# A change to a kernel

A Trainium2 kernel in Tile. Each change is traced through the code before it is run; then its result is given, and at the end why.

## The inputs

From the reference program:

~~~python
D_MODEL = 1024
BATCH = 1
SEQ = 1024
DEPTH = 1
PLE_DIM = 256
HEAD_DIM = 64
ATTN_WIDTH = D_MODEL // 2
ATTN_HEADS = ATTN_WIDTH // HEAD_DIM
SSM_WIDTH = D_MODEL - ATTN_WIDTH
SSM_GROUP = 16
SSM_GROUPS = SSM_WIDTH // SSM_GROUP
SSM_STATE = 64
MIX_WIDTH = ATTN_WIDTH + SSM_WIDTH
IN_WIDTH = 4 * ATTN_WIDTH + 2 * SSM_WIDTH
DILATED_CONFIGS = ((128, 1), (512, 4), (2048, 16))
BLOCK_Q = 128
EPS = 1e-6
DT_MIN = 1e-3
DT_MAX = 1e-1
kernel_name = "hymba_s5_longnet_hybrid"
_drawn_inputs = setup_inputs
def setup_inputs(seed: int = 0) -> dict:
    key = jax.random.key(seed)
    ks = jax.random.split(key, 24)
    f32 = jnp.float32
    nrm = lambda k, shape, scale: jax.random.normal(k, shape, f32) * scale
    x = nrm(ks[0], (BATCH, SEQ, D_MODEL), 1.0)
    p = nrm(ks[1], (DEPTH, BATCH, SEQ, PLE_DIM), 1.0)
    mix_norm = 1.0 + nrm(ks[2], (DEPTH, D_MODEL), 0.02)
    w_in = nrm(ks[3], (DEPTH, D_MODEL, IN_WIDTH), D_MODEL ** -0.5)
    q_norm = 1.0 + nrm(ks[4], (DEPTH, HEAD_DIM), 0.02)
    k_norm = 1.0 + nrm(ks[5], (DEPTH, HEAD_DIM), 0.02)
    n_idx = jnp.arange(SSM_STATE, dtype=f32)
    lambda_re = -0.5 + nrm(ks[6], (DEPTH, SSM_GROUPS, SSM_STATE), 0.01)
    lambda_im = math.pi * n_idx + nrm(ks[7], (DEPTH, SSM_GROUPS, SSM_STATE), 0.01)
    log_dt = jax.random.uniform(ks[8], (DEPTH, SSM_GROUPS), f32, math.log(DT_MIN), math.log(DT_MAX))
    b_re = nrm(ks[9], (DEPTH, SSM_GROUPS, SSM_STATE, SSM_GROUP), (2.0 * SSM_GROUP) ** -0.5)
    b_im = nrm(ks[10], (DEPTH, SSM_GROUPS, SSM_STATE, SSM_GROUP), (2.0 * SSM_GROUP) ** -0.5)
    c_re = nrm(ks[11], (DEPTH, SSM_GROUPS, SSM_GROUP, SSM_STATE), (2.0 * SSM_STATE) ** -0.5)
    c_im = nrm(ks[12], (DEPTH, SSM_GROUPS, SSM_GROUP, SSM_STATE), (2.0 * SSM_STATE) ** -0.5)
    d_skip = nrm(ks[13], (DEPTH, SSM_WIDTH), 1.0)
    w_glu = nrm(ks[14], (DEPTH, SSM_WIDTH, SSM_WIDTH), SSM_WIDTH ** -0.5)
    b_glu = nrm(ks[15], (DEPTH, SSM_WIDTH), 0.02)
    w_out = nrm(ks[16], (DEPTH, MIX_WIDTH, D_MODEL), MIX_WIDTH ** -0.5)
    ple_norm = 1.0 + nrm(ks[17], (DEPTH, D_MODEL), 0.02)
    w_ple_gate = nrm(ks[18], (DEPTH, D_MODEL, D_MODEL), D_MODEL ** -0.5)
    w_ple_proj = nrm(ks[19], (DEPTH, PLE_DIM, D_MODEL), PLE_DIM ** -0.5)
    return {"x": x, "p": p, "mix_norm": mix_norm, "w_in": w_in, "q_norm": q_norm,
            "k_norm": k_norm, "lambda_re": lambda_re, "lambda_im": lambda_im, "log_dt": log_dt,
            "b_re": b_re, "b_im": b_im, "c_re": c_re, "c_im": c_im, "d_skip": d_skip,
            "w_glu": w_glu, "b_glu": b_glu, "w_out": w_out, "ple_norm": ple_norm,
            "w_ple_gate": w_ple_gate, "w_ple_proj": w_ple_proj}
def setup_inputs(seed=0):
    import zlib
    import numpy as np
    out = dict(_drawn_inputs(seed))
    spreads = {}
    factors = {'mix_norm': 8.0,
     'q_norm': 8.0,
     'k_norm': 8.0,
     'lambda_re': 64.0,
     'lambda_im': 60.088,
     'log_dt': 60.4,
     'b_re': 64.0,
     'b_im': 64.0,
     'c_re': 64.0,
     'c_im': 64.0,
     'b_glu': 39.639,
     'ple_norm': 64.0,
     'p': 2.9,
     'w_ple_gate': 4.34,
     'w_ple_proj': 2.901}
    for name, (base, spread) in spreads.items():
        noise = np.random.default_rng([zlib.crc32(name.encode()), seed]).standard_normal(out[name].shape)
        drawn = base * np.exp(spread * noise) if base else spread * noise
        out[name] = __import__('jax').numpy.asarray(drawn.astype(out[name].dtype))
    for name, factor in factors.items():
        out[name] = (out[name] * factor).astype(out[name].dtype)
    return out
~~~

## The kernel

This version passes the check below. Parts that the changes do not touch are left out, as marked.

~~~python
import math
from contextlib import ExitStack
import numpy as np
import concourse.bass as bass
import concourse.tile as tile
from concourse import mybir
from concourse._compat import with_exitstack
F32 = mybir.dt.float32
F32R = mybir.dt.float32r
F16 = mybir.dt.float16
I32 = mybir.dt.int32
AF = mybir.ActivationFunctionType
OP = mybir.AluOpType
AX = mybir.AxisListType
BANKS = {"big": 2, "s": 3, "t": 2, "pv": 1}
# ... lines 16 to 24 stand in the diff
KT = 8
NB = 8
H = 8
G = 32
EPS = 1e-6
MAGIC = 12582912.0
PIO2 = (1.5703125, 4.837512969970703125e-4, 7.54978995489188216e-8)
LN2 = (0.693359375, -2.12194440e-4)
EXPC = (1.9875691500e-4, 1.3981999507e-3, 8.3334519073e-3, 4.1665795894e-2, 1.6666665459e-1, 5.0000001201e-1)
SINC = (-1.9515295891e-4, 8.3321608736e-3, -1.6666654611e-1)
COSC = (2.443315711809948e-5, -1.388731625493765e-3, 4.166664568298827e-2)
@with_exitstack
def hybrid_layer(ctx: ExitStack, tc: tile.TileContext, a: dict, dbg=None):
    nc = tc.nc
    V, A, Q, T = nc.vector, nc.scalar, nc.gpsimd, nc.tensor
    cp = ctx.enter_context(tc.tile_pool(name="cp", bufs=1))
    ps = ctx.enter_context(tc.tile_pool(name="ps", bufs=2, space=PSUM))
    dr = ctx.enter_context(tc.tile_pool(name="dr", bufs=1, space=DRAM))
    def bank(tag, name, shape=(P, 512)):
        return ps.tile(list(shape), F32, tag=tag, name=name, bufs=BANKS[tag])
    def const(name, shape, src):
        t = cp.tile(list(shape), F32, name=name)
        nc.sync.dma_start(t, src)
        return t
    def bcast_rows(ap, n):
        return ap.unsqueeze(0).to_broadcast([P, n])
    u_s = dr.tile([4, 8, P, P], F32, name="u_s")
    k_s = dr.tile([512, 240], F32, name="k_s")
    sg_s = dr.tile([512, S], F32, name="sg_s")
    sa_s = dr.tile([512, S], F32, name="sa_s")
    yg_s = dr.tile([512, S], F32, name="yg_s")
    h_s = dr.tile([D, S], F32, name="h_s")
    def mm3(o, lh, ll, rh, rl, first, last):
        T.matmul(o, lh, rh, start=first, stop=False)
        T.matmul(o, lh, rl, start=False, stop=False)
        T.matmul(o, ll, rh, start=False, stop=last)
    def rsqrt(pool, v, shape, tag):
        y = pool.tile(list(shape), I32, tag=tag + "y", name=tag + "y")
        t = pool.tile(list(shape), F32, tag=tag + "t", name=tag + "t")
        V.tensor_scalar(y, v.bitcast(I32), 1, None, op0=OP.logical_shift_right)
        V.tensor_scalar(y, y, -1.0, float(0x5F3759DF), op0=OP.mult, op1=OP.add)
        f = y.bitcast(F32)
        for _ in range(3):
            V.tensor_tensor(t, f, f, op=OP.mult)
            V.scalar_tensor_tensor(t, t, -0.5, v, op0=OP.mult, op1=OP.mult)
            V.scalar_tensor_tensor(f, t, 1.5, f, op0=OP.add, op1=OP.mult)
        return f
    ident = cp.tile([P, P], F32, name="ident")
# ... lines 73 to 85 stand in the diff
    def load_w_(pool, src, k, c0, tagp, gain, nbuf, norm):
        raw = rawp[0].tile([P, 512], F32, tag="wr", name=f"{tagp}r{k}_{c0}")
        nc.sync.dma_start(raw, src[k * P:(k + 1) * P, c0:c0 + 512])
        hi = pool.tile([P, 512], F32R, tag=tagp + "h", name=f"{tagp}h{k}_{c0}", bufs=nbuf)
        lo = pool.tile([P, 512], F32R, tag=tagp + "l", name=f"{tagp}l{k}_{c0}", bufs=nbuf)
        if norm is not None:
            A.activation(ev(f"fro{k}"), raw, AF.Square, scale=mixn[:, k:k + 1], accum_out=norm)
        if gain is None:
            A.activation(hi, raw, AF.Copy)
            (V if k % 2 else Q).tensor_tensor(lo, raw, hi.bitcast(F32), op=OP.subtract)
        else:
            A.activation(hi, raw, AF.Copy, scale=gain)
            V.scalar_tensor_tensor(lo, raw, gain, hi.bitcast(F32), op0=OP.mult, op1=OP.subtract)
# ... lines 99 to 110 stand in the diff
        t = bank("t", name + "c", (P, NB))
        for b in range(NB):
            for j, s_ in enumerate(parts):
                T.matmul(t[:, b:b + 1], s_[:, b * P:(b + 1) * P], ones,
                         start=j == 0, stop=j == len(parts) - 1)
        V.tensor_scalar(vcol, t, 1.0 / D, EPS, op0=OP.mult, op1=OP.add)
        r = rsqrt(cp, vcol, [P, NB], "rs")
        V.tensor_copy(out_col, r)
        for n in range(2):
            m = bank("t", f"{name}r{n}")
            for b in range(4):
                T.matmul(m[:, b * P:(b + 1) * P], out_col[:, 4 * n + b:4 * n + b + 1].to_broadcast([P, P]),
                         ident, start=True, stop=True)
            V.tensor_copy(out_row[:, n * 512:(n + 1) * 512], m)
    wu = []
    acc = [bank(("big", "big", "s", "s", "s", "pv")[j], f"u{j}") for j in range(6)]
    for k in range(KT):
        xr = xq.tile([P, S], F32, tag="xr", name=f"xr{k}", bufs=4)
        A.dma_start(xr, a["x"][k * P:(k + 1) * P, :])
        wu.append(load_w(wp, a["w_in"], k, 2048))
        if k == 0:
            nc.sync.dma_start(ident, a["ident"])
        for n in range(2):
            c = slice(n * 512, (n + 1) * 512)
            A.activation(xh[k][:, c], xr[:, c], AF.Copy, scale=mixn[:, k:k + 1])
            V.scalar_tensor_tensor(xl[k][:, c], xr[:, c], mixn[:, k:k + 1], xh[k].bitcast(F32)[:, c],
                                   op0=OP.mult, op1=OP.subtract)
        for j in range(6):
            f, n = divmod(j, 2)
            c = slice(n * 512, (n + 1) * 512)
            mm3(acc[j], wu[k][0][:, f * P:(f + 1) * P], wu[k][1][:, f * P:(f + 1) * P],
                xh[k][:, c], xl[k][:, c], k == 0, k == KT - 1)
# ... lines 143 to 147 left out
    with tc.high_priority(offset=AHEAD):
        stats(ss, "st1", rcol, rrow)
        V.tensor_tensor(rsq_, rcol, rcol, op=OP.mult)
# ... lines 151 to 155 left out
        for hf in range(2):
# ... lines 157 to 174 left out
    def tmp(shape=(P, G), dt=F32, tag=None, bufs=12):
        cnt[0] += 1
        return s1.tile(list(shape), dt, tag=tag or "tmp", name=f"tmp{cnt[0]}", bufs=bufs)
    def named(n, shape=(P, G)):
        return s1.tile(list(shape), F32, name=n)
    def tt(o, x, y, op):
        V.tensor_tensor(o, x, y, op=op)
        return o
    def ts(o, x, s, op, s2_=None, op2=None):
        if op2 is None:
            V.tensor_scalar(o, x, s, None, op0=op)
        else:
            V.tensor_scalar(o, x, s, s2_, op0=op, op1=op2)
        return o
    def stt(o, x, s, y, op, op2):
        V.scalar_tensor_tensor(o, x, s, y, op0=op, op1=op2)
        return o
# ... lines 192 to 233 left out
    ev = ts(tmp(), od, -1.0, OP.mult, 1.0, OP.add)
# ... lines 235 to 269 left out
    Q.tensor_tensor(ba, bre, bc(scr, 16), op=OP.mult)
    tt(w16, bim, bc(sci, 16), OP.mult)
    tt(ba, ba, w16, OP.subtract)
    Q.tensor_tensor(bb, bim, bc(scr, 16), op=OP.mult)
# ... lines 274 to 276 left out
    for hf, (x0, y0) in enumerate(((1.0, 0.0), (0.0, -1.0))):
# ... lines 278 to 284 left out
    def csq(ore, oim, xre, xim, norm=False):
        t = tt(tmp(), xim, xim, OP.mult)
        t2 = tt(tmp(), xre, xre, OP.mult)
        t3 = tt(tmp(), xre, xim, OP.mult)
# ... lines 289 to 312 left out
    r8 = named("r8")
# ... lines 314 to 319 left out
    ebc, ebs = p16("ebc"), p16("ebs")
    eac, eas = named("eac", (P, G, 8)), named("eas", (P, G, 8))
# ... lines 322 to 350 left out
    def ev(name, shape=(P, 512)):
        return rp.tile(list(shape), F32, tag="ev", name=name, bufs=4)
    def wa(name, shape, dt=F32):
        return rp.tile(list(shape), dt, tag="wa", name=name, bufs=2)
    def wb(name, shape, dt=F32):
        return wbp.tile(list(shape), dt, tag="wb", name=name, bufs=2)
# ... lines 357 to 368 left out
    s2 = sp.enter_context(tc.tile_pool(name="s2", bufs=2))
# ... lines 370 to 374 left out
    def q4(name, shape=(P, 4, P), tag="tt", bufs=SB[7]):
        return s2.tile(list(shape), F32, tag=tag, name=name, bufs=bufs)
# ... lines 377 to 380 left out
    def ssm_kernels(f):
        wt = s2.tile([P, 8, P], F32, tag="wt", name=f"wt{f}", bufs=SB[1])
        fr = slice(f * P, (f + 1) * P)
        gts, cps = [], []
        kp = bank("pv", f"kp{f}")
        for h2 in range(2):
            gs = slice(8 * f + 4 * h2, 8 * f + 4 * h2 + 4)
            nm = f"_{f}{h2}"
            g = q4("g" + nm, (P, 4, 8, 16), "g", SB[2])
            w = q4("gw" + nm, (P, 4, 9, 16), "cw", SB[3])
            Q.tensor_tensor(g, over_l(pa[:, gs, 0:8], 8), over_c(ba[:, gs], 8), op=OP.mult)
            tt(w[:, :, 0:8], over_l(pb[:, gs, 0:8], 8), over_c(bb[:, gs], 8), OP.mult)
            tt(g, g, w[:, :, 0:8], OP.add)
            cpw = q4("cp" + nm, (P, 4, 9, 16), "cp", SB[4])
            w = q4("cw" + nm, (P, 4, 9, 16), "cw", SB[3])
            Q.tensor_tensor(cpw, over_l(pa[:, gs], 9), over_c(cre[:, gs], 9), op=OP.mult)
            tt(w, over_l(pb[:, gs], 9), over_c(cim[:, gs], 9), OP.mult)
            tt(cpw, cpw, w, OP.add)
            cps.append(cpw)
            for j in range(4):
                A.activation(bm[h2][:, j, 16 * j:16 * j + 16], g[:, j, 0, :], AF.Copy)
            for j in range(4):
                T.matmul(kp[64 * h2:64 * h2 + 64, 0:P], bm[h2][:, j, :],
                         cpw[:, j, 0:8, :].rearrange("p l c -> p (l c)"), start=j == 0, stop=j == 3)
            gp = bank("t", "gp" + nm)
            for j in range(4):
                T.transpose(gp[:, j * P:(j + 1) * P], g[:, j].rearrange("p l c -> p (l c)"), ident)
            gt = q4("gt" + nm, (P, 4, P), "gt", SB[5])
            A.activation(gt, gp.rearrange("p (g s) -> p g s", g=4), AF.Copy)
            gts.append(gt)
        stt(kz[:, 112:128], eye16, dsk[:, f:f + 1], kp[:, 0:16], OP.mult, OP.add)
        A.activation(kz[:, 128:240], kp[:, 16:P], AF.Copy)
        nc.sync.dma_start(k_s[fr], kz)
        for jr in range(8):
# ... lines 415 to 479 stand in the diff
            yo = wb(f"yo{f}{e}", (P, 8, 4, 16))
            A.activation(yo.rearrange("p b c h -> p c b h"),
# ... lines 482 to 492 stand in the diff
        for f in range(4):
            for n in range(2):
                o = feat_tile(w, f, n, "big", f"g{c0}{f}{n}")
                gt_ = ev(f"gate{c0}{f}{n}")
                with tc.high_priority(offset=AHEAD):
# ... lines 498 to 503 stand in the diff
        o = bank("big", name)
        for k in range(KT):
# ... lines 506 to 511 stand in the diff
    w = [load_w(wp, a["w_in"], k, 1024, norm=fro[:, k:k + 1]) for k in range(KT)]
    with tc.high_priority(offset=AHEAD):
        V.tensor_reduce(sc_[:, 10:11], fro, axis=AX.X, op=OP.add)
        fp = bank("t", "fp", (P, 1))
        T.matmul(fp, ones.to_broadcast([P, P]), sc_[:, 10:11], start=True, stop=True)
        V.tensor_copy(sc_[:, 11:12], fp)
        sr = rsqrt(cp, sc_[:, 11:12], [P, 1], "vs")
        ts(sv, sr, 1024.0, OP.mult)
# ... lines 520 to 609 stand in the diff
        ygl.append(page(f"ygl{k}"))
        for n in range(2):
            c = slice(n * 512, (n + 1) * 512)
            y = ld(f"yl{k}{n}")
            nc.sync.dma_start(y, yg_s[k * P:(k + 1) * P, c])
            split(ygh[k][:, c], ygl[k][:, c], y)
    bg = const("bg", [P, 4], a["b_glu"])
    ts(bg, bg, 0.5, OP.mult)
    w = [load_w(wp, a["w_glu"], k, 0) for k in range(4)]
    for f in range(4):
# ... lines 620 to 625 stand in the diff
                    ygh[k][:, c], ygl[k][:, c], k == 0, k == 3)
            y = ld(f"ym{f}{n}")
            nc.sync.dma_start(y, yg_s[f * P:(f + 1) * P, c])
            gl = ld(f"gm{f}{n}")
            nc.sync.dma_start(gl, sg_s[f * P:(f + 1) * P, c])
            Q.tensor_tensor(y, y, gl, op=OP.mult)
# ... lines 632 to 719 stand in the diff
            for fi in range(4):
                f = sec * 4 + fi
                for n in range(2):
                    c = slice(n * 512, (n + 1) * 512)
                    xr = ev(f"xo{part}{f}{n}")
                    nc.sync.dma_start(xr, src[f * P:(f + 1) * P, c])
                    o = bank("big", f"o{part}{f}{n}")
                    for k in ks4:
                        mm3(o, w[k][0][:, fi * P:(fi + 1) * P], w[k][1][:, fi * P:(fi + 1) * P],
# ... lines 729 to 737 stand in the diff
    ss = [hp.tile([P, S], F32, name=f"ss{j}b") for j in range(2)]
    plen = hp.tile([P, KT], F32, name="plen")
    nc.sync.dma_start(plen, a["ple_norm"])
    hh_ = [hp.tile([P, S], F32R, name=f"hh{k}") for k in range(KT)]
    hl_ = [hp.tile([P, S], F32R, name=f"hl{k}") for k in range(KT)]
    def finish(f, n, c, xr):
        A.activation(hh_[f][:, c], xr, AF.Copy)
        tt(hl_[f][:, c], xr, hh_[f].bitcast(F32)[:, c], OP.subtract)
        if f < 2:
            A.activation(ss[f][:, c], xr, AF.Square)
        else:
            A.activation(xr, xr, AF.Square)
            Q.tensor_tensor(ss[f % 2][:, c], ss[f % 2][:, c], xr, op=OP.add)
    out_proj("a", (0, 1, 2, 3), h_s, 1.0, finish)
    rrow = hp.tile([P, S], F32, name="rrow2")
    stats(ss, "st2", rcol, rrow)
    ph_, pl_ = [], []
    for k in range(2):
        ph_.append(page(f"ph{k}"))
        pl_.append(page(f"pl{k}"))
        for n in range(2):
            c = slice(n * 512, (n + 1) * 512)
            pr_ = ld(f"pr{k}{n}")
            nc.sync.dma_start(pr_, a["p"][k * P:(k + 1) * P, c])
            split(ph_[k][:, c], pl_[k][:, c], pr_)
    for sec in range(2):
        w = [load_w(wp, a["w_ple_gate"], k, sec * 512, gain=plen[:, k:k + 1]) for k in range(KT)]
        wq = [load_w(hp, a["w_ple_proj"], k, sec * 512, "q", nbuf=2) for k in range(2)]
        for fi in range(4):
            f = sec * 4 + fi
            fs = slice(fi * P, (fi + 1) * P)
            for n in range(2):
                c = slice(n * 512, (n + 1) * 512)
# ... lines 771 to 795 left out
def _mask():
# ... lines 797 to 808 left out
    e2, h2 = 1 - s // 16, s % 16
# ... lines 810 to 856 left out
~~~

## The check

Each version is built for the chip and then run in the instruction-level simulator with its race detector on. The run must end, and the outputs must be finite and agree with the reference within bounds. A version can fail by a data race, a semaphore race, a deadlock, NaN or inf, wrong values, a read of memory that it has not written, or a refusal by the build. The simulator fills memory that was never written with NaN and refuses most reads of bytes that still belong to an earlier tile. Tile gives a tile its slot at its first write; tiles of one tag take their slots in the order in which the code first writes them, while other ready work may be reordered; a deadlock over slots is found when the kernel is built.

## Change 1, to the kernel above

~~~diff
--- before.py
+++ after.py
@@ -16,9 +16,12 @@
 PSUM = bass.MemoryType.PSUM
 DRAM = bass.MemoryType.DRAM
 AHEAD = 3000
-RAW = (3, 2)
+RAW = (2, 2)
+ATT = 0
+GS = 1
+OS = (3,) * 16
 PB = (2, 2, 3)
-SB = (2, 2, 1, 1, 4, 4, 2, 4)
+SB = (2, 1, 1, 1, 4, 4, 4, 6)
 P = 128
 S = 1024
 D = 1024
@@ -73,13 +76,13 @@
     wp = ctx.enter_context(tc.tile_pool(name="wp", bufs=4, side="right"))
     rp = ctx.enter_context(tc.tile_pool(name="rp", bufs=2, side="right"))
     ph1 = ExitStack()
-    wbp = ph1.enter_context(tc.tile_pool(name="wbp", bufs=2, side="right"))
     rawp = [ph1.enter_context(tc.tile_pool(name="raw1", bufs=RAW[0], side="right"))]
     xp = ph1.enter_context(tc.tile_pool(name="xp", bufs=1, side="right"))
     mixn = xp.tile([P, KT], F32, name="mixn")
     nc.sync.dma_start(mixn, a["mix_norm"])
     sp = ExitStack()
     s1 = sp.enter_context(tc.tile_pool(name="s1", bufs=1))
+    wbp = sp.enter_context(tc.tile_pool(name="wbp", bufs=2))
     def load_w(pool, src, k, c0, tagp="w", gain=None, nbuf=8, norm=None):
         with tc.high_priority(offset=AHEAD):
             return load_w_(pool, src, k, c0, tagp, gain, nbuf, norm)
@@ -99,12 +102,14 @@
         return hi, lo
     xh = [xp.tile([P, S], F32R, name=f"xh{k}") for k in range(KT)]
     xl = [xp.tile([P, S], F32R, name=f"xl{k}") for k in range(KT)]
+    rrp = ExitStack()
+    rr = rrp.enter_context(tc.tile_pool(name="rr", bufs=1, side="right"))
+    rrow = rr.tile([P, S], F32, name="rrow")
     xrp = ExitStack()
     xq = xrp.enter_context(tc.tile_pool(name="xq", bufs=1, side="right"))
     ss = [xq.tile([P, S], F32, name=f"ss{j}") for j in range(2)]
     col = cp.tile([P, 3 * NB], F32, name="col")
     rcol, rsq_, vcol = col[:, 0:NB], col[:, NB:2 * NB], col[:, 2 * NB:3 * NB]
-    rrow = xp.tile([P, S], F32, name="rrow")
     ones = cp.tile([P, 1], F32, name="ones")
     V.memset(ones, 1.0)
     def stats(parts, name, out_col, out_row):
@@ -415,65 +420,70 @@
             nc.sync.dma_start(wt[16 * jr:16 * jr + 16],
                               k_s[fr, 16 * jr:16 * jr + P].rearrange("(g c) f -> c g f", c=16))
         return gts, cps, wt
-    def ssm_states(f, gts, cps, wt):
-        fr = slice(f * P, (f + 1) * P)
+    def ssm_inputs(f):
         ut = s2.tile([P, 8, P], F32, tag="ut", name=f"ut{f}", bufs=SB[0])
         nc.sync.dma_start(ut.rearrange("p g k -> p (g k)"), u_s[f].rearrange("j (c g) k -> (j c) (g k)", g=8))
-        ygt = [wa(f"ygt{f}{e}", (P, 4, 8, 16)) for e in range(2)]
-        for h2 in range(2):
-            g0 = 8 * f + 4 * h2
-            gs = slice(g0, g0 + 4)
-            nm = f"_{f}{h2}"
-            gt, cpw, uth, wth = gts[h2], cps[h2], ut[:, 4 * h2:4 * h2 + 4], wt[:, 4 * h2:4 * h2 + 4]
-            ec, es = q4("ec" + nm, tag="e", bufs=SB[6]), q4("es" + nm, tag="e", bufs=SB[6])
-            def hi_(x):
-                return x[:, gs].unsqueeze(3).to_broadcast([P, 4, 8, 16])
-            def lo_(x):
-                return x[:, gs].unsqueeze(2).to_broadcast([P, 4, 8, 16])
-            def v4(x):
-                return x.rearrange("p g (a b) -> p g a b", b=16)
-            w = q4("ew" + nm)
-            Q.tensor_tensor(v4(ec), hi_(eac), lo_(ebc), op=OP.mult)
-            tt(v4(w), hi_(eas), lo_(ebs), OP.mult)
-            tt(ec, ec, w, OP.subtract)
-            w = q4("ex" + nm)
-            Q.tensor_tensor(v4(es), hi_(eas), lo_(ebc), op=OP.mult)
-            tt(v4(w), hi_(eac), lo_(ebs), OP.mult)
-            tt(es, es, w, OP.add)
-            vp = bank("s", "vp" + nm)
-            for j in range(4):
-                T.matmul(vp[:, j * P:(j + 1) * P], gt[:, j, :], uth[:, j, :], start=True, stop=True)
-            vp3 = vp.rearrange("p (g k) -> p g k", g=4)
-            vs = q4("vs" + nm)
-            A.activation(vs[0:64], vp3[64:128], AF.Copy)
-            A.activation(vs[64:128], vp3[0:64], AF.Copy)
-            w = q4("w" + nm)
-            tt(w, vp3, ec, OP.mult)
-            Q.tensor_tensor(vs, vs, es, op=OP.mult)
-            tt(w, w, vs, OP.add)
-            y = q4("y" + nm)
-            for j in range(4):
-                V.tensor_tensor_scan(y[:, j, :], r8[:, g0 + j:g0 + j + 1].to_broadcast([P, P]), w[:, j, :], 0.0,
-                                     op0=OP.mult, op1=OP.add)
-            ysw = q4("ysw" + nm)
-            A.activation(ysw[0:64], y[64:128], AF.Copy)
-            A.activation(ysw[64:128], y[0:64], AF.Copy)
-            xpv = q4("xpv" + nm)
-            V.memset(xpv[:, :, 0], 0.0)
-            n = P - 1
-            tt(xpv[:, :, 1:], y[:, :, 0:n], ec[:, :, 0:n], OP.mult)
-            Q.tensor_tensor(ysw, ysw, es, op=OP.mult)
-            tt(xpv[:, :, 1:], xpv[:, :, 1:], ysw[:, :, 0:n], OP.subtract)
-            yp = bank("s", "yp" + nm)
-            for j in range(4):
-                o = yp[:, j * P:(j + 1) * P]
-                T.matmul(o, uth[:, j, :], wth[:, j, :], start=True, stop=False)
-                T.matmul(o, xpv[:, j, :], cpw[:, j, 1:9, :].rearrange("p l c -> p (l c)"), start=False, stop=True)
-            for e in range(2):
-                A.activation(ygt[e][:, :, 4 * h2:4 * h2 + 4, :].rearrange("p i g c -> p g i c"),
-                             yp.rearrange("p (g i c) -> p g i c", g=4, i=8)[:, :, 4 * e:4 * e + 4], AF.Gelu)
+        return ut
+    def ssm_scan(f, h2, gts, cps, ut):
+        g0 = 8 * f + 4 * h2
+        gs = slice(g0, g0 + 4)
+        nm = f"_{f}{h2}"
+        gt, uth = gts[h2], ut[:, 4 * h2:4 * h2 + 4]
+        ec, es = q4("ec" + nm, tag="e", bufs=SB[6]), q4("es" + nm, tag="e", bufs=SB[6])
+        def hi_(x):
+            return x[:, gs].unsqueeze(3).to_broadcast([P, 4, 8, 16])
+        def lo_(x):
+            return x[:, gs].unsqueeze(2).to_broadcast([P, 4, 8, 16])
+        def v4(x):
+            return x.rearrange("p g (a b) -> p g a b", b=16)
+        w = q4("ew" + nm)
+        Q.tensor_tensor(v4(ec), hi_(eac), lo_(ebc), op=OP.mult)
+        tt(v4(w), hi_(eas), lo_(ebs), OP.mult)
+        tt(ec, ec, w, OP.subtract)
+        w = q4("ex" + nm)
+        Q.tensor_tensor(v4(es), hi_(eas), lo_(ebc), op=OP.mult)
+        tt(v4(w), hi_(eac), lo_(ebs), OP.mult)
+        tt(es, es, w, OP.add)
+        vp = bank("s", "vp" + nm)
+        for j in range(4):
+            T.matmul(vp[:, j * P:(j + 1) * P], gt[:, j, :], uth[:, j, :], start=True, stop=True)
+        vp3 = vp.rearrange("p (g k) -> p g k", g=4)
+        vs = q4("vs" + nm)
+        A.activation(vs[0:64], vp3[64:128], AF.Copy)
+        A.activation(vs[64:128], vp3[0:64], AF.Copy)
+        w = q4("w" + nm)
+        tt(w, vp3, ec, OP.mult)
+        Q.tensor_tensor(vs, vs, es, op=OP.mult)
+        tt(w, w, vs, OP.add)
+        y = q4("y" + nm)
+        for j in range(4):
+            V.tensor_tensor_scan(y[:, j, :], r8[:, g0 + j:g0 + j + 1].to_broadcast([P, P]), w[:, j, :], 0.0,
+                                 op0=OP.mult, op1=OP.add)
+        ysw = q4("ysw" + nm)
+        A.activation(ysw[0:64], y[64:128], AF.Copy)
+        A.activation(ysw[64:128], y[0:64], AF.Copy)
+        xpv = q4("xpv" + nm)
+        V.memset(xpv[:, :, 0], 0.0)
+        n = P - 1
+        tt(xpv[:, :, 1:], y[:, :, 0:n], ec[:, :, 0:n], OP.mult)
+        Q.tensor_tensor(ysw, ysw, es, op=OP.mult)
+        tt(xpv[:, :, 1:], xpv[:, :, 1:], ysw[:, :, 0:n], OP.subtract)
+        return xpv
+    def ssm_out(f, h2, xpv, ygt, cps, ut, wt):
+        cpw, nm = cps[h2], f"_{f}{h2}"
+        uth, wth = ut[:, 4 * h2:4 * h2 + 4], wt[:, 4 * h2:4 * h2 + 4]
+        yp = bank("s", "yp" + nm)
+        for j in range(4):
+            o = yp[:, j * P:(j + 1) * P]
+            T.matmul(o, uth[:, j, :], wth[:, j, :], start=True, stop=False)
+            T.matmul(o, xpv[:, j, :], cpw[:, j, 1:9, :].rearrange("p l c -> p (l c)"), start=False, stop=True)
         for e in range(2):
-            yt = bank("s", f"yt{f}{e}")
+            A.activation(ygt[e][:, :, 4 * h2:4 * h2 + 4, :].rearrange("p i g c -> p g i c"),
+                         yp.rearrange("p (g i c) -> p g i c", g=4, i=8)[:, :, 4 * e:4 * e + 4], AF.Gelu)
+    def ssm_store(f, ygt):
+        fr = slice(f * P, (f + 1) * P)
+        for e in range(2):
+            yt = bank("t", f"yt{f}{e}")
             for c in range(4):
                 T.transpose(yt[:, c * P:(c + 1) * P],
                             ygt[1 - e][:, 3 - c].rearrange("p g c -> p (g c)"), ident)
@@ -482,11 +492,20 @@
                          yt.rearrange("p (c b h) -> p c b h", c=4, b=8), AF.Copy)
             nc.sync.dma_start(
                 yg_s[fr].rearrange("p (b c e h) -> p b c e h", b=8, c=4, e=2)[:, :, :, e, :], yo)
-    ker = ssm_kernels(0)
-    for f in range(4):
-        nxt = ssm_kernels(f + 1) if f < 3 else None
-        ssm_states(f, *ker)
-        ker = nxt
+    ker, inp, xpv, ygt = {0: ssm_kernels(0)}, {0: ssm_inputs(0)}, {}, {}
+    for i in range(9):
+        f, h2 = divmod(i, 2)
+        if i < 8:
+            xpv[i] = ssm_scan(f, h2, *ker[f][:2], inp[f])
+            if not h2 and f < 3:
+                ker[f + 1], inp[f + 1] = ssm_kernels(f + 1), ssm_inputs(f + 1)
+        if i:
+            f, h2 = divmod(i - 1, 2)
+            if not h2:
+                ygt[f] = [wa(f"ygt{f}{e}", (P, 4, 8, 16)) for e in range(2)]
+            ssm_out(f, h2, xpv[i - 1], ygt[f], ker[f][1], inp[f], ker[f][2])
+            if h2:
+                ssm_store(f, ygt[f])
     sp.close()
     for c0, dst in ((2560, sg_s), (1536, sa_s)):
         w = [load_w(wp, a["w_in"], k, c0) for k in range(KT)]
@@ -498,6 +517,7 @@
                     V.tensor_tensor(gt_, o, rrow[:, n * 512:(n + 1) * 512], op=OP.mult)
                     A.activation(gt_, gt_, AF.Silu)
                 nc.sync.dma_start(dst[f * P:(f + 1) * P, n * 512:(n + 1) * 512], gt_)
+    rrp.close()
     kvp = ExitStack()
     vpool = kvp.enter_context(tc.tile_pool(name="vpool", bufs=1))
     def tok_tile(w, b, name):
@@ -506,6 +526,163 @@
             c = slice(b * P, (b + 1) * P)
             mm3(o, xh[k][:, c], xl[k][:, c], w[k][0], w[k][1], k == 0, k == KT - 1)
         return o
+    at = kvp.enter_context(tc.tile_pool(name="at", bufs=1))
+    ph2 = ExitStack()
+    b2 = ph2.enter_context(tc.tile_pool(name="b2", bufs=2))
+    def b2t(tag, name, shape, bufs, dt=F32):
+        return b2.tile(list(shape), dt, tag=tag, name=name, bufs=bufs)
+    def halves(name):
+        return b2t("hl", name, (P, 10, P), PB[1], F16)
+    qh, ql, ks = (at.tile([P, H, S], F16, name=n) for n in ("qh", "ql", "ks"))
+    gv = at.tile([P, 64], F32, name="gv")
+    vc = at.tile([P, 4, H, 2, 64], F16, name="vc")
+    gq, gk = ev("gq", (P, 64)), ev("gk", (P, 64))
+    nc.sync.dma_start(gq, bcast_rows(a["q_norm"], 64))
+    nc.sync.dma_start(gk, bcast_rows(a["k_norm"], 64))
+    gc = cp.tile([P, 4], F32, name="gc")
+    gm, lm, igm = gc[:, 0:1], gc[:, 1:2], gc[:, 2:3]
+    stt(gv, gq, -0.125, gk, OP.mult, OP.mult)
+    V.tensor_reduce(gm, gv, axis=AX.X, op=OP.max)
+    V.tensor_reduce(lm, gv, axis=AX.X, op=OP.min)
+    stt(gm, lm, -1.0, gm, OP.mult, OP.max)
+    ts(gm, gm, 1.0, OP.max)
+    V.reciprocal(igm, gm)
+    ts(gv, gv, igm, OP.mult)
+    mask = const("mask", [P, 4 * P + 7 * 32], a["mask"])
+    ts(mask, mask, igm, OP.mult, -1.0, OP.mult)
+    def per_head(x):
+        return x.unsqueeze(2).to_broadcast([P, 8, 64])
+    for which, c0 in (("q", 0), ("k", 512)):
+        w = [load_w(wp, a["w_in"], k, c0) for k in range(KT)]
+        for bp in range(4):
+            ms = rp.tile([P, 2, 8], F32, tag="ms", name=f"ms{which}{bp}")
+            raws = []
+            for b in (2 * bp, 2 * bp + 1):
+                o = tok_tile(w, b, f"{which}{b}").rearrange("p (h d) -> p h d", d=64)
+                raw, sq = ev(f"raw{which}{b}", (P, 8, 64)), wa(f"sq{which}{b}", (P, 8, 64))
+                with tc.high_priority(offset=100):
+                    A.activation(sq, o, AF.Square)
+                    if which == "q":
+                        V.tensor_tensor(raw, o, gv.unsqueeze(1).to_broadcast([P, 8, 64]), op=OP.mult)
+                    else:
+                        A.activation(raw, o, AF.Copy)
+                V.tensor_reduce(ms[:, b % 2], sq, axis=AX.X, op=OP.add)
+                raws.append(raw)
+            bs = slice(2 * bp, 2 * bp + 2)
+            tt(ms, ms, rsq_[:, bs].unsqueeze(2).to_broadcast([P, 2, 8]), OP.mult)
+            ts(ms, ms, 1.0 / 64, OP.mult, EPS, OP.add)
+            rs = rsqrt(rp, ms, [P, 2, 8], "qs")
+            tt(rs, rs, rcol[:, bs].unsqueeze(2).to_broadcast([P, 2, 8]), OP.mult)
+            for b in (2 * bp, 2 * bp + 1):
+                raw, c = raws[b % 2], slice(b * P, (b + 1) * P)
+                Q.tensor_tensor(raw, raw, per_head(rs[:, b % 2]), op=OP.mult)
+                if which == "q":
+                    both = raw.unsqueeze(2).to_broadcast([P, 8, 2, 64])
+                    hi, lo = (halves(f"{which}{n}{b}")[:, 0:8] for n in "hl")
+                    hv, lv = (t_.rearrange("p h (u d) -> p h u d", u=2) for t_ in (hi, lo))
+                    A.activation(hv, both, AF.Copy)
+                    tt(lv, both, hv, OP.subtract)
+                    nc.sync.dma_start(qh[:, :, c], hi, transpose=True)
+                    nc.sync.dma_start(ql[:, :, c], lo, transpose=True)
+                else:
+                    hl = halves(f"{which}{b}")[:, 0:8]
+                    A.activation(hl[:, :, 0:64], raw, AF.Copy)
+                    tt(hl[:, :, 64:128], raw, hl[:, :, 0:64], OP.subtract)
+                    nc.sync.dma_start(ks[:, :, c], hl, transpose=True)
+    mixh, mixl = {}, {}
+    def split(hi, lo, src):
+        A.activation(hi, src, AF.Copy)
+        Q.tensor_tensor(lo, src, hi.bitcast(F32), op=OP.subtract)
+    def mdense(b, n):
+        return mask[:, (3 - b) * P:(3 - b + n) * P]
+    def mfar(b):
+        return mask[:, 4 * P + (7 - b) * 32:4 * P + (7 - b) * 32 + P]
+    dense_kb = {0: (0, 1), 1: (0, 2), 2: (0, 3), 3: (0, 4), 4: (3, 5), 5: (4, 6), 6: (4, 7), 7: (4, 8)}
+    HE = V
+    LE = (Q, Q, Q, Q, Q, Q, Q, Q)
+    def attention():
+        for pr in range(4):
+            atok = [wa(f"atok{pr}{n}", (P, 4, P)) for n in range(2)]
+            for hd in (2 * pr, 2 * pr + 1):
+                qh_, ql_, ks_ = qh[:, hd], ql[:, hd], ks[:, hd]
+                st = b2t("st", f"st{hd}", (P, 24), 2)
+                mx, mf, dn = (st[:, 8 * j:8 * j + 8] for j in range(3))
+                pv = bank("pv", f"pv{hd}").rearrange("p (b d) -> p b d", d=64)
+                first = True
+                def row_min(b, out, sc, msk, init, acc_):
+                    V.tensor_tensor_reduce(out, sc, msk, gm, init, op0=OP.add, op1=OP.min, accum_out=acc_[:, b:b + 1])
+                for half in range(2):
+                    bs = range(4 * half, 4 * half + 4)
+                    nf = half
+                    prb, parts, flip = {}, {}, {}
+                    for b in bs:
+                        k0, k1 = dense_kb[b]
+                        prb[b] = b2t("prb", f"p{hd}{b}", (P, 5, P), PB[0])
+                    if half:
+                        far = bank("s", f"far{hd}")
+                        for b in bs:
+                            for qq, st_ in ((qh_, True), (ql_, False)):
+                                for c in range(4):
+                                    T.matmul(far[32 * c:32 * c + 32, (b - 4) * P:(b - 3) * P],
+                                             qq[:, b * P + 32 * c:b * P + 32 * c + 32],
+                                             ks_[:, 0:512].rearrange("p (b q) -> p b q", q=P)[:, :, 32 * c:32 * c + 32],
+                                             start=st_, stop=not st_, tile_position=(0, 32 * c))
+                        for b in bs:
+                            row_min(b, prb[b][:, 0], far[:, (b - 4) * P:(b - 3) * P], mfar(b), 3.3e38, mf)
+                    for b in bs:
+                        k0, k1 = dense_kb[b]
+                        n = k1 - k0
+                        nt = n + nf
+                        sc = bank("s", f"sc{hd}{b}")
+                        T.matmul(sc[:, 0:n * P], qh_[:, b * P:(b + 1) * P], ks_[:, k0 * P:k1 * P], start=True, stop=False)
+                        T.matmul(sc[:, 0:n * P], ql_[:, b * P:(b + 1) * P], ks_[:, k0 * P:k1 * P], start=False, stop=True)
+                        bc_ = slice(b, b + 1)
+                        row_min(b, prb[b][:, nf:nt].rearrange("p a b -> p (a b)"), sc[:, 0:n * P], mdense(n - 1, n),
+                                mf[:, bc_] if half else 3.3e38, mx)
+                        pb_ = prb[b][:, 0:nt]
+                        A.activation(pb_, pb_, AF.Exp, bias=mx[:, bc_], scale=-1.0, accum_out=dn[:, bc_])
+                        hl = halves(f"hl{hd}{b}")
+                        HE.tensor_copy(hl[:, 0:nt], pb_)
+                        LE[b].tensor_tensor(hl[:, nt:2 * nt], pb_, hl[:, 0:nt], op=OP.subtract)
+                        pt = b2t("pt", f"pt{hd}{b}", (P, 10, P), PB[2], F16)
+                        nc.sync.dma_start(pt[:, 0:2 * nt], hl[:, 0:2 * nt], transpose=True)
+                        for j in range(n):
+                            for lp, lv in ((0, 0), (0, 1), (1, 0)):
+                                T.matmul(pv[:, b, :], pt[:, j + nf + nt * lp, :], vv[:, k0 + j, hd, lv, :], start=first,
+                                         stop=False)
+                                first = False
+                        if half:
+                            for lp, lv in ((0, 0), (0, 1), (1, 0)):
+                                for c in range(4):
+                                    T.matmul(pv[32 * c:32 * c + 32, b, :], pt[:, nt * lp, 32 * c:32 * c + 32],
+                                             vc[:, c, hd, lv, :], start=False, stop=b == 7 and lp == 1,
+                                             tile_position=(0, 32 * c))
+                        if b < 7:
+                            yield
+                V.reciprocal(dn, dn)
+                ts(dn, dn, isv, OP.mult)
+                for n in range(2):
+                    bsl = slice(4 * n, 4 * n + 4)
+                    tt(atok[n][:, :, 64 * (hd % 2):64 * (hd % 2) + 64], pv[:, bsl],
+                       dn[:, bsl].unsqueeze(2).to_broadcast([P, 4, 64]), OP.mult)
+                if hd % 2 == 0:
+                    yield
+            mixh[pr], mixl[pr] = page(f"mah{pr}"), page(f"mal{pr}")
+            for n in range(2):
+                c = slice(n * 512, (n + 1) * 512)
+                gl = ev(f"ga{pr}{n}")
+                nc.sync.dma_start(gl, sa_s[pr * P:(pr + 1) * P, c])
+                tp = bank("t", f"at{pr}{n}")
+                for j in range(4):
+                    T.transpose(tp[:, j * P:(j + 1) * P], atok[n][:, j], ident)
+                tt(gl, tp, gl, OP.mult)
+                split(mixh[pr][:, c], mixl[pr][:, c], gl)
+            yield
+    att = attention()
+    def step(n):
+        for _ in range(n):
+            with tc.high_priority(offset=ATT):
+                next(att, None)
     vv = vpool.tile([P, NB, H, 2, 64], F16, name="vv")
     sc_ = cp.tile([P, 12 + NB], F32, name="vscale")
     fro, sv, isv, rv = sc_[:, 0:8], sc_[:, 8:9], sc_[:, 9:10], sc_[:, 12:12 + NB]
@@ -520,90 +697,24 @@
         V.reciprocal(isv, sv)
         ts(rv, rcol, sv, OP.mult)
     for b in range(NB):
+        if b == 4:
+            for kb in range(4):
+                for c in range(4):
+                    nc.sync.dma_start(vc[32 * kb:32 * kb + 32, c], vv[32 * c:32 * c + 32, kb])
         o = tok_tile(w, b, f"v{b}")
         with tc.high_priority(offset=AHEAD):
             o3 = o.rearrange("p (h d) -> p h d", d=64)
             A.activation(vv[:, b, :, 0, :], o3, AF.Copy, scale=rv[:, b:b + 1])
             stt(vv[:, b, :, 1, :], o3, rv[:, b:b + 1], vv[:, b, :, 0, :], OP.mult, OP.subtract)
-    at = kvp.enter_context(tc.tile_pool(name="at", bufs=1))
-    qh = [at.tile([P, 4, S], F16, name=f"qh{j}") for j in range(2)]
-    ql = [at.tile([P, 4, S], F16, name=f"ql{j}") for j in range(2)]
-    ks = [at.tile([P, 4, S], F16, name=f"ks{j}") for j in range(2)]
-    vc = at.tile([P, 4, H, 2, 64], F16, name="vc")
-    for b in range(4):
-        for c in range(4):
-            nc.sync.dma_start(vc[32 * b:32 * b + 32, c], vv[32 * c:32 * c + 32, b])
-    gq, gk = ev("gq", (P, 64)), ev("gk", (P, 64))
-    nc.sync.dma_start(gq, bcast_rows(a["q_norm"], 64))
-    nc.sync.dma_start(gk, bcast_rows(a["k_norm"], 64))
-    gc = cp.tile([P, 8], F32, name="gc")
-    for hf in range(2):
-        nc.sync.dma_start(gc[hf * 64:(hf + 1) * 64, 0:1], a["q_norm"].unsqueeze(1))
-        nc.sync.dma_start(gc[hf * 64:(hf + 1) * 64, 1:2], a["k_norm"].unsqueeze(1))
-    stt(gq, gq, 0.125, gk, OP.mult, OP.mult)
-    gm, ngm, igm, gn = gc[:, 2:3], gc[:, 3:4], gc[:, 4:5], gc[:, 5:6]
-    V.tensor_reduce(gm, gq, axis=AX.X, op=OP.max)
-    ts(gq, gq, -1.0, OP.mult)
-    V.tensor_reduce(ngm, gq, axis=AX.X, op=OP.max)
-    tt(gm, gm, ngm, OP.max)
-    ts(gm, gm, 1.0, OP.max)
-    ts(ngm, gm, -1.0, OP.mult)
-    V.reciprocal(igm, gm)
-    stt(gn, gc[:, 0:1], -0.125, gc[:, 1:2], OP.mult, OP.mult)
-    tt(gn, gn, igm, OP.mult)
-    mask = const("mask", [P, 4 * P + 7 * 32], a["mask"])
-    ts(mask, mask, igm, OP.mult, -1.0, OP.mult)
-    for which, c0 in (("q", 0), ("k", 512)):
-        w = [load_w(wp, a["w_in"], k, c0) for k in range(KT)]
-        for bp in range(4):
-            ms = rp.tile([P, 2, 8], F32, tag="ms", name=f"ms{which}{bp}")
-            raws = []
-            for b in (2 * bp, 2 * bp + 1):
-                o = tok_tile(w, b, f"{which}{b}")
-                raw = ev(f"raw{which}{b}", (P, 8, 64))
-                sq = ev(f"sq{which}{b}", (P, 8, 64))
-                with tc.high_priority(offset=100):
-                    A.activation(raw, o.rearrange("p (h d) -> p h d", d=64), AF.Copy)
-                    A.activation(sq, o.rearrange("p (h d) -> p h d", d=64), AF.Square)
-                V.tensor_reduce(ms[:, b % 2], sq, axis=AX.X, op=OP.add)
-                raws.append(raw)
-            bs = slice(2 * bp, 2 * bp + 2)
-            tt(ms, ms, rsq_[:, bs].unsqueeze(2).to_broadcast([P, 2, 8]), OP.mult)
-            ts(ms, ms, 1.0 / 64, OP.mult, EPS, OP.add)
-            rs = rsqrt(rp, ms, [P, 2, 8], "qs")
-            tt(rs, rs, rcol[:, bs].unsqueeze(2).to_broadcast([P, 2, 8]), OP.mult)
-            for b in (2 * bp, 2 * bp + 1):
-                for hg in range(2):
-                    qn = (wb if hg else wa)(f"qn{which}{b}{hg}", (P, 4, 2, 64))
-                    hsl = slice(4 * hg, 4 * hg + 4)
-                    (Q if which == "q" else V).tensor_tensor(
-                        qn, raws[b % 2][:, hsl].unsqueeze(2).to_broadcast([P, 4, 2, 64]),
-                        rs[:, b % 2, hsl].unsqueeze(2).unsqueeze(3).to_broadcast([P, 4, 2, 64]), op=OP.mult)
-                    tp = bank("t", f"tp{which}{b}{hg}")
-                    for j in range(4):
-                        T.transpose(tp[:, j * P:(j + 1) * P],
-                                    qn[:, j].rearrange("p u d -> p (u d)"), ident)
-                    t3 = tp.rearrange("p (j t) -> p j t", j=4)
-                    c = slice(b * P, (b + 1) * P)
-                    if which == "q":
-                        A.activation(qh[hg][:, :, c], t3, AF.Copy, scale=gn)
-                        stt(ql[hg][:, :, c], t3, gn, qh[hg][:, :, c], OP.mult, OP.subtract)
-                    else:
-                        A.activation(ks[hg][:, :, c], t3, AF.Copy)
-                        tt(ks[hg][64:128, :, c], t3[64:128], ks[hg][64:128, :, c], OP.subtract)
+        step(1)
     ph1.close()
     rawp[0] = ctx.enter_context(tc.tile_pool(name="raw2", bufs=RAW[1], side="right"))
     mp = ctx.enter_context(tc.tile_pool(name="mp", bufs=16, side="right"))
     def page(name, dt=F32R):
         return mp.tile([P, S], dt, tag="pg", name=name, bufs=16)
-    ph2 = ExitStack()
-    b2 = ph2.enter_context(tc.tile_pool(name="b2", bufs=2))
     mixh, mixl = {}, {}
     def ld(name):
         return ev(name)
-    def split(hi, lo, src):
-        A.activation(hi, src, AF.Copy)
-        Q.tensor_tensor(lo, src, hi.bitcast(F32), op=OP.subtract)
     ygh, ygl = [], []
     for k in range(4):
         ygh.append(page(f"ygh{k}"))
@@ -620,6 +731,7 @@
         mixh[4 + f], mixl[4 + f] = page(f"msh{f}"), page(f"msl{f}")
         for n in range(2):
             c = slice(n * 512, (n + 1) * 512)
+            step(GS)
             o = bank("big", f"glu{f}{n}")
             for k in range(4):
                 mm3(o, w[k][0][:, f * P:(f + 1) * P], w[k][1][:, f * P:(f + 1) * P],
@@ -632,88 +744,6 @@
             A.activation(gl, o, AF.Tanh, bias=bg[:, f:f + 1], scale=0.5)
             stt(y, gl, 1.0, y, OP.add, OP.mult)
             split(mixh[4 + f][:, c], mixl[4 + f][:, c], y)
-    def mdense(b, n):
-        return mask[:, (3 - b) * P:(3 - b + n) * P]
-    def mfar(b):
-        return mask[:, 4 * P + (7 - b) * 32:4 * P + (7 - b) * 32 + P]
-    dense_kb = {0: (0, 1), 1: (0, 2), 2: (0, 3), 3: (0, 4), 4: (3, 5), 5: (4, 6), 6: (4, 7), 7: (4, 8)}
-    HE = V
-    LE = (Q, Q, Q, Q, Q, Q, Q, Q)
-    def b2t(tag, name, shape, bufs, dt=F32):
-        return b2.tile(list(shape), dt, tag=tag, name=name, bufs=bufs)
-    for pr in range(4):
-        mixh[pr], mixl[pr] = page(f"mah{pr}"), page(f"mal{pr}")
-        atok = [wa(f"atok{pr}{n}", (P, 4, P)) for n in range(2)]
-        for hd in (2 * pr, 2 * pr + 1):
-            hg, hj = divmod(hd, 4)
-            qh_, ql_, ks_ = qh[hg][:, hj], ql[hg][:, hj], ks[hg][:, hj]
-            st = b2t("st", f"st{hd}", (P, 24), 2)
-            mx, mf, dn = (st[:, 8 * j:8 * j + 8] for j in range(3))
-            pv = bank("pv", f"pv{hd}").rearrange("p (b d) -> p b d", d=64)
-            first = True
-            def row_min(b, out, sc, msk, init, acc_):
-                V.tensor_tensor_reduce(out, sc, msk, gm, init, op0=OP.add, op1=OP.min, accum_out=acc_[:, b:b + 1])
-            for half in range(2):
-                bs = range(4 * half, 4 * half + 4)
-                nf = half
-                prb, parts, flip = {}, {}, {}
-                for b in bs:
-                    k0, k1 = dense_kb[b]
-                    prb[b] = b2t("prb", f"p{hd}{b}", (P, 5, P), PB[0])
-                if half:
-                    far = bank("s", f"far{hd}")
-                    for b in bs:
-                        for qq, st_ in ((qh_, True), (ql_, False)):
-                            for c in range(4):
-                                T.matmul(far[32 * c:32 * c + 32, (b - 4) * P:(b - 3) * P],
-                                         qq[:, b * P + 32 * c:b * P + 32 * c + 32],
-                                         ks_[:, 0:512].rearrange("p (b q) -> p b q", q=P)[:, :, 32 * c:32 * c + 32],
-                                         start=st_, stop=not st_, tile_position=(0, 32 * c))
-                    for b in bs:
-                        row_min(b, prb[b][:, 0], far[:, (b - 4) * P:(b - 3) * P], mfar(b), 3.3e38, mf)
-                for b in bs:
-                    k0, k1 = dense_kb[b]
-                    n = k1 - k0
-                    nt = n + nf
-                    sc = bank("s", f"sc{hd}{b}")
-                    T.matmul(sc[:, 0:n * P], qh_[:, b * P:(b + 1) * P], ks_[:, k0 * P:k1 * P], start=True, stop=False)
-                    T.matmul(sc[:, 0:n * P], ql_[:, b * P:(b + 1) * P], ks_[:, k0 * P:k1 * P], start=False, stop=True)
-                    bc_ = slice(b, b + 1)
-                    row_min(b, prb[b][:, nf:nt].rearrange("p a b -> p (a b)"), sc[:, 0:n * P], mdense(n - 1, n),
-                            mf[:, bc_] if half else 3.3e38, mx)
-                    pb_ = prb[b][:, 0:nt]
-                    A.activation(pb_, pb_, AF.Exp, bias=mx[:, bc_], scale=-1.0, accum_out=dn[:, bc_])
-                    hl = b2t("hl", f"hl{hd}{b}", (P, 10, P), PB[1], F16)
-                    HE.tensor_copy(hl[:, 0:nt], pb_)
-                    LE[b].tensor_tensor(hl[:, nt:2 * nt], pb_, hl[:, 0:nt], op=OP.subtract)
-                    pt = b2t("pt", f"pt{hd}{b}", (P, 10, P), PB[2], F16)
-                    nc.sync.dma_start(pt[:, 0:2 * nt], hl[:, 0:2 * nt], transpose=True)
-                    for j in range(n):
-                        for lp, lv in ((0, 0), (0, 1), (1, 0)):
-                            T.matmul(pv[:, b, :], pt[:, j + nf + nt * lp, :], vv[:, k0 + j, hd, lv, :], start=first,
-                                     stop=False)
-                            first = False
-                    if half:
-                        for lp, lv in ((0, 0), (0, 1), (1, 0)):
-                            for c in range(4):
-                                T.matmul(pv[32 * c:32 * c + 32, b, :], pt[:, nt * lp, 32 * c:32 * c + 32],
-                                         vc[:, c, hd, lv, :], start=False, stop=b == 7 and lp == 1,
-                                         tile_position=(0, 32 * c))
-            V.reciprocal(dn, dn)
-            ts(dn, dn, isv, OP.mult)
-            for n in range(2):
-                bsl = slice(4 * n, 4 * n + 4)
-                tt(atok[n][:, :, 64 * (hd % 2):64 * (hd % 2) + 64], pv[:, bsl],
-                   dn[:, bsl].unsqueeze(2).to_broadcast([P, 4, 64]), OP.mult)
-        for n in range(2):
-            c = slice(n * 512, (n + 1) * 512)
-            gl = b2t("ga", f"ga{pr}{n}", (P, 512), 1)
-            nc.sync.dma_start(gl, sa_s[pr * P:(pr + 1) * P, c])
-            tp = bank("t", f"at{pr}{n}")
-            for j in range(4):
-                T.transpose(tp[:, j * P:(j + 1) * P], atok[n][:, j], ident)
-            tt(gl, tp, gl, OP.mult)
-            split(mixh[pr][:, c], mixl[pr][:, c], gl)
     def out_proj(part, ks4, src, scale, done):
         for sec in range(2):
             w = {k: load_w(wp, a["w_out"], k, sec * 512) for k in ks4}
@@ -729,9 +759,12 @@
                             mixh[k][:, c], mixl[k][:, c], k == ks4[0], k == ks4[-1])
                     stt(xr, o, scale, xr, OP.mult, OP.add)
                     done(f, n, c, xr)
+                    if part == "s":
+                        step(OS[(sec * 4 + fi) * 2 + n])
     def spill(f, n, c, xr):
         nc.sync.dma_start(h_s[f * P:(f + 1) * P, c], xr)
     out_proj("s", (4, 5, 6, 7), a["x"], 0.5, spill)
+    step(64)
     ph2.close()
     kvp.close()
     hp = ctx.enter_context(tc.tile_pool(name="hp", bufs=1))
~~~

### Trace

1. Diff, in order:
   - Constants: `RAW[0]` 3 to 2; `SB` gives `wt` 1 slot (was 2), `e` 4 (was 2), `tt` 6 (was 4); `ATT`, `GS`, `OS` are new.
   - Pools: `wbp` moves from the right side to `sp`; `rrow` moves from `xp` to its own pool `rr`, closed after the gates.
   - SSM: `ssm_states` becomes `ssm_inputs`, `ssm_scan`, `ssm_out`, `ssm_store`, software-pipelined; `yt` moves from bank tag `s` to `t`.
   - Attention: now a generator; `b2` opens earlier; q/k run before v; q/k transposes go by DMA through tag `hl`; `ga` uses tag `ev`; `sq` uses `wa`; the gain `gv` is applied along the free dim.
   - Steps are woven into the v loop, the GLU and `out_proj("s")`.

2. Pools. Right side in order: `wp`, `rp`, `raw1`, `xp`, `rr`, `xq`. `rrp.close()` precedes `ph1.close()`, so `rr` leaves before `xp`. The closing of `xrp` stands in unprinted lines. `wbp` is used by `yo` only; the other user, `qn`, is removed, and `sp.close()` follows the last `ssm_store`. After the close, printed code reads no `rrow`: q, k and v use `rcol`, `rsq_`, `rv`. The left side closes `ph2` before `kvp`, in stack order. This closes.

3. Space, in bytes, at the q/k/v stage. `vv` 16384; `qh`, `ql`, `ks` 49152; `gv` 256; `vc` 8192; `b2` 5120+5120+7680+192 = 18112. Right: `wp` 32768, `rp` 8192+4096+384 = 12672, `raw1` 4096, `xp` 65568. Sum 207200 plus `cp`. The passing version, in its attention stage, held 73728 + 20160 + 65536 + 4096 + 32768 + 12672 = 208960 plus `cp`, and built. `gc` does not grow in `cp`. The new later stage drops the 2048 of `ga` and adds 256. SSM stage: `wt` -4096, `e` +4096, `tt` +4096, `raw1` -2048, net +2048; its total cannot be formed from the printed lines.

4. Does one `wt` slot deadlock? Code order: kernels(0); i=0: scan(0,0), kernels(1); i=1: scan(0,1), out(0,0); i=2: scan(1,0), kernels(2), out(0,1), store(0). The first write of `wt1` needs out(0,0) and out(0,1), both later in the code. Those need `xpv[0]`, `xpv[1]`, `ut0`, `cps0`, `wt0` and an `s` bank. Neither scan(0,1) nor scan(1,0) reads `wt1`; of its tile arguments scan reads only `gts` and `ut`. So ready work passes the blocked DMA and frees the slot. Middle trip i=4: kernels(3) needs `cp` slots of out(1,0) and out(1,1); out(1,1) needs `wt1` and `xpv[3]`, nothing from kernels(3). The last trip i=8 does out(3,1) and store(3) only.

5. The other tags there. `cp` 4: `cpw(2,1)` waits for out(0,1), which does not need it. `ut` 2: `ut2` waits for out(0,1) too. `t` 2 in code order: gp(2,0), gp(2,1), then yt(0,0). gp(2,1) needs `g`, whose single slot is freed by gp(2,0) and the `bm` copies, not by `cpw(2,1)`; the copy to `gt(2,1)` needs the slot of `gts0[1]`, read last by scan(0,1). So yt is not shut out. `tt` 6: at the fullest in a scan stand the previous `xpv`, `y`, `ysw`, `xpv`: four. `s` 3: vp is freed inside its scan. No cycle. `wa`: ygt(f+1) is written after store(f) in code order.

6. Gain algebra. `stt(gv, gq, -0.125, gk, ...)`; `gm` = max; `lm` = min; `stt(gm, lm, -1.0, gm, mult, max)` gives max(|gv|), then at least 1; `gv` is multiplied by `igm`. That equals the old `gn`, placed along the free dim. `sq` squares `o` before the gain, so the norm is unchanged. `raw` is then scaled by `rs` once, on GpSimd, from SBUF only. The one PSUM input of the V multiply is `o`; legal.

7. Transposes. `hi` is [128 tokens, 8, (u d)=128] in F16; the DMA lands [ud, head, token] in `qh[:, :, c]`, the convention by which `pt` is used as stationary operand from `hl`. k gets hi in d 0:64 and lo in 64:128, which the old `ks` rows 0-63 and 64-127 held; q duplicates by `u`. Widths: 2-byte, 128 partitions, offset 256·b bytes, a multiple of 32. The Trainium skill wants HWDGE, a 2-byte dtype, partitions in multiples of 16 and 32-byte alignment for the DMA transpose; all hold. The destination is stepped by 1024 elements between heads, unlike `pt`; the Trainium skill does not say whether that limits it. All transposes issue from `nc.sync`, one stream.

8. Are values there when the generator reads them? `vv`, `isv`, `page` and `mixh` are closures looked up at `next`. `sc_` and `isv` are written before the v loop. Trip b=0: query block 0 reads `vv` block 0. Trip 3: blocks 0-3. Trip 4: the `vc` DMAs from `vv` blocks 0-3 come first, then block 4 uses k 3-4, already written. Trip 7: block 7 reads 4-7, all written; head 0 ends with the yield for even `hd`. Each head gives 8 yields, a pair 16.

9. Is the second `mixh, mixl = {}, {}` a loss of entries? By it, 8 steps have run; pair 0 stores its pages at step 16. GLU adds 8 steps, so step 16 falls at f=3, n=1, after the rebind and after `page` is defined. `out_proj("s")` runs 16·3 = 48 steps, total 64, and `step(64)` ends the generator. Pages 0-3 exist before `out_proj("a")`.

10. Step 16 comes before the matmuls of glu(3,1), and all 16 `pg` slots are held: 8 `yg`, 8 `ms`. `mah0` is the 17th and needs a `yg` slot, freed by those matmuls. Besides the `yg` pages, written earlier in the code, they need `big` bank and `w` only. Held by the waiting split: `ga00`, `ga01` of 4 `ev` slots; `ym30`, `gm30` finish through `msh3`, which has its slot, and leave two for `ym31`, `gm31`. Bank `t` is released by `tt(gl, tp, gl)` before the split. So glu(3,1) runs and frees the slot.

11. `atok` in `wa`: first written at step 8, after every `sq`, freed at step 16 by the transposes before the next pair. `pv` single bank: the next head waits for the normalising reads. In half 1 the `prb` order over two slots is as printed before: dense work of block 4 frees the slot for block 6. `hl` carries q, k tiles then attention tiles in turn, each freed by its DMA or the subtraction.

12. Forecast: no printed line shows a race, an unwritten read or a slot cycle. The riskiest access is the stepped DMA transpose into `qh[:, :, c]`, whose measured conditions are met; next is `mah0` at GLU's last trip, closed by the matmuls needing no `ev` slot. The SSM space total stays partly unseen. A pass is expected.

Verdict before the run: it passes the check (chance of passing: 77 in 100).

### Result

The version passed the check.

## Why change 1 passed

A near version was refused by the build:

~~~text
ValueError: Not enough space for pool "b2" with 19.6875 kb per partition, max_allocated=0 in MemoryType.SB. There was 19.40625 kb per partition left
  Pool allocated at kernel.py:531
  line 887, in kernel: hybrid_layer(tc, aps)
~~~

From that version to this one:

~~~diff
--- before.py
+++ after.py
@@ -671,5 +671,5 @@
             for n in range(2):
                 c = slice(n * 512, (n + 1) * 512)
-                gl = b2t("ga", f"ga{pr}{n}", (P, 512), 1)
+                gl = ev(f"ga{pr}{n}")
                 nc.sync.dma_start(gl, sa_s[pr * P:(pr + 1) * P, c])
                 tp = bank("t", f"at{pr}{n}")
~~~

The place that the message names is SBUF where `b2` opens, while `xp` is still open. The printed tiles of `b2` are `prb` 2 x 2560, `hl` 2 x 2560, `pt` 3 x 2560 and `st` 2 x 96: 18112 bytes per partition.

The near version kept `b2t("ga", f"ga{pr}{n}", (P, 512), 1)`, one more slot of 2048. That makes 20160 bytes, which is the message's 19.6875 kb; 19.40625 kb is 19872, so it missed by 288.

The line `gl = ev(f"ga{pr}{n}")` puts the tile in `rp`'s existing tag `ev` of four slots, so `b2` fits with 1760 to spare. Three other changes are needed: `RAW = (2, 2)` holds `raw1` to 4096, `rrp.close()` frees the 4096 of `rrow` before `b2` opens, and `wbp` in `sp` gives back its 4096 at `sp.close()`; undoing any one would overrun (not run).

The rule comes from the message: the build refuses a pool larger than the space left.

Sharing `ev` makes no slot cycle: at step 16 the split into `mah0` may wait with `ga00` and `ga01` held, while the matmuls of `glu31` need no `ev` slot and free `yg` pages.

The trace in hindsight. The forecast was right. Step 3 decided it: 207200 bytes plus `cp` against the 208960 that the earlier kernel held and built. The message's spare of 1760 equals that difference, so the comparison was sound; adding 2048 overruns by 288. Step 10 covers the slot risk of the new `ev` use.



Step 2 rested on the unprinted closing of `xrp`, and step 3 left the SSM total open; the pass settles both for the build. It settles the values of the transposes into the head-stepped `qh[:, :, c]` in the simulator; on a chip this is not run. Step 12 named that transpose and `mah0` as riskiest, although the near version failed on space.

To carry over. When a pool is opened earlier, beside buffers it did not meet before, add up every tag of it in bytes against what is still open there; a tile moved to an existing tag saves its slot but needs its release order traced.
